# A change to a kernel

A Trainium2 kernel in raw Bass. Each change is traced through the code before it is run; then its result is given, and at the end why.

## The inputs

From the reference program:

~~~python
D_MODEL = 1024
BATCH = 1
SEQ = 512
DEPTH = 2
DEC_BATCH = 1
DEC_SEQ = 64
PAST_LEN = 256
CHUNK = 64
N_MIXERS = 2
N_LAYERS_A = (DEPTH + 1) // 2
N_LAYERS_B = DEPTH // 2
HEAD_DIM = 64
N_HEADS_A = 16
N_KV_A = 4
GQA_REP = N_HEADS_A // N_KV_A
N_IDX_HEADS = 8
IDX_DIM = 64
IDX_ROPE_DIM = 32
TOPK_CAP = 256
N_HEADS_B = 16
D_FF = -(-8 * D_MODEL // (3 * 256)) * 256
ROPE_THETA = 10000.0
QBLOCK = 128
EPS = 1e-6
FORGET_BIAS_MEAN = 3.0
A_WIDTHS = (N_HEADS_A * HEAD_DIM, N_KV_A * HEAD_DIM, N_KV_A * HEAD_DIM, N_IDX_HEADS * IDX_DIM, IDX_DIM, N_IDX_HEADS)
A_IN = sum(A_WIDTHS)
B_INNER = N_HEADS_B * HEAD_DIM
B_WIDTHS = (B_INNER, B_INNER, B_INNER, B_INNER, N_HEADS_B)
B_IN = sum(B_WIDTHS)
kernel_name = "dsa_fox_streaming_encoder_step"
_drawn_inputs = setup_inputs
def setup_inputs(seed: int = 0) -> dict:
    key = jax.random.key(seed)
    ks = jax.random.split(key, 24)
    def nrm(k, shape, s):
        return jax.random.normal(k, shape, jnp.float32) * s
    d = D_MODEL
    return {
        "x_prompt": nrm(ks[0], (BATCH, SEQ, d), 1.0),
        "x_sample": nrm(ks[1], (DEC_BATCH, DEC_SEQ, d), 1.0),
        "cache_a_k": nrm(ks[2], (N_LAYERS_A, DEC_BATCH, PAST_LEN, N_KV_A, HEAD_DIM), 1.0),
        "cache_a_v": nrm(ks[3], (N_LAYERS_A, DEC_BATCH, PAST_LEN, N_KV_A, HEAD_DIM), 1.0),
        "cache_a_kidx": nrm(ks[4], (N_LAYERS_A, DEC_BATCH, PAST_LEN, IDX_DIM), 1.0),
        "cache_b_k": nrm(ks[5], (N_LAYERS_B, DEC_BATCH, PAST_LEN, N_HEADS_B, HEAD_DIM), 1.0),
        "cache_b_v": nrm(ks[6], (N_LAYERS_B, DEC_BATCH, PAST_LEN, N_HEADS_B, HEAD_DIM), 1.0),
        "cache_b_logf": jax.nn.log_sigmoid(FORGET_BIAS_MEAN + nrm(ks[7], (N_LAYERS_B, DEC_BATCH, PAST_LEN, N_HEADS_B), 1.0)),
        "c_prompt": nrm(ks[8], (BATCH, d), 1.0),
        "c_sample": nrm(ks[9], (DEC_BATCH, d), 1.0),
        "w_ada": nrm(ks[10], (DEPTH, d, 6 * d), 0.5 * d ** -0.5),
        "b_ada": nrm(ks[11], (DEPTH, 6 * d), 0.01),
        "g_mix": 1.0 + nrm(ks[12], (DEPTH, d), 0.02),
        "g_ffn": 1.0 + nrm(ks[13], (DEPTH, d), 0.02),
        "w_in_a": nrm(ks[14], (N_LAYERS_A, d, A_IN), d ** -0.5),
        "w_out_a": nrm(ks[15], (N_LAYERS_A, N_HEADS_A * HEAD_DIM, d), (N_HEADS_A * HEAD_DIM) ** -0.5),
        "w_in_b": nrm(ks[16], (N_LAYERS_B, d, B_IN), d ** -0.5),
        "b_forget": FORGET_BIAS_MEAN + nrm(ks[17], (N_LAYERS_B, N_HEADS_B), 0.1),
        "w_out_b": nrm(ks[18], (N_LAYERS_B, B_INNER, d), B_INNER ** -0.5),
        "w_ffn_in": nrm(ks[19], (DEPTH, d, 2 * D_FF), d ** -0.5),
        "w_ffn_out": nrm(ks[20], (DEPTH, D_FF, d), D_FF ** -0.5),
        "w_ada_final": nrm(ks[21], (d, 2 * d), 0.5 * d ** -0.5),
        "b_ada_final": nrm(ks[22], (2 * d,), 0.01),
        "g_final": 1.0 + nrm(ks[23], (d,), 0.02),
    }
def setup_inputs(seed=0):
    import zlib
    import numpy as np
    out = dict(_drawn_inputs(seed))
    spreads = {}
    factors = {'cache_b_k': 4.822,
     'cache_b_v': 3.725,
     'cache_b_logf': 8.0,
     'b_ada': 3.345,
     'g_mix': 2.806,
     'g_ffn': 7.159,
     'b_ada_final': 4.275,
     'g_final': 3.028}
    for name, (base, spread) in spreads.items():
        noise = np.random.default_rng([zlib.crc32(name.encode()), seed]).standard_normal(out[name].shape)
        drawn = base * np.exp(spread * noise) if base else spread * noise
        out[name] = __import__('jax').numpy.asarray(drawn.astype(out[name].dtype))
    for name, factor in factors.items():
        out[name] = (out[name] * factor).astype(out[name].dtype)
    return out
~~~

## The kernel

This version passes the check below. Parts that the changes do not touch are left out, as marked.

~~~python
from contextlib import ExitStack
import numpy as np
import concourse.bass as bass
from concourse import mybir
from concourse.alu_op_type import AluOpType as ALU
F32 = mybir.dt.float32
F32R = mybir.dt.float32r
BF16 = mybir.dt.bfloat16
ACT = mybir.ActivationFunctionType
ds = bass.ds
P = 128
D = 1024
NP_, NS = 512, 64
TOK = NP_ + NS
# ... lines 15 to 17 left out
HD = 64
KT = D // P
NQT = NP_ // P
PAIRS = 8
NG = 4
DFF = 2816
HT = DFF // P // 2
# ... lines 25 to 29 left out
WCOL = HT * P
# ... lines 31 to 34 left out
U_KIW = 0
U_QI = 1
# ... lines 37 to 39 left out
U_OA = U_Q + PAIRS
U_F0 = U_OA + KT
FFN_N = 2 * HT + KT
U_FG = U_F0 + 2 * FFN_N
U_B = U_FG + 1
U_OB = U_B + 4 * PAIRS
U_F1 = U_OB + KT
# ... lines 47 to 51 left out
T_A = 27
T_LF = T_A + 9 * PAIRS // 2
T_B0 = T_LF + 1
T_LFO = T_B0 + 2
T_B = T_B0 + 5
ACT_N0, ACT_N1, ACT_N2, ACT_OB, ACT_N3 = (KT * i for i in range(5))
# ... lines 58 to 82 left out
def encoder_step(nc, i, o):
    ctx = ExitStack()
    with ctx:
        def sem(name):
            return ctx.enter_context(nc.semaphore(name))
        def sb(name, shape, dt=F32, scope=ctx):
            return scope.enter_context(nc.sbuf_tensor(name, shape, dt))
        x = sb("x", [P, KT, TOK])
        act_hi = sb("act_hi", [P, KT, TOK], F32R)
        act_lo = sb("act_lo", [P, KT, TOK], F32R)
# ... lines 93 to 123 left out
        sb("norm_pad", [P, 2 * HT * TOK + 2 * TOK - KT * TOK - 10 * 512], scope=s)
# ... lines 125 to 130 left out
        hid_hi = sb("hid_hi", [P, HT, TOK], F32R, scope=s)
        hid_lo = sb("hid_lo", [P, HT, TOK], F32R, scope=s)
# ... lines 133 to 174 left out
        pTs_a = sb("pTs_a", [P, 3, P], scope=b)
        ada_raw2 = sb("ada_raw2", [P, 2048], scope=b)
        b.close()
        a.close()
        b = ExitStack()
        fw = ExitStack()
# ... lines 181 to 186 stand in the diff
        one_row = sb("one_row", [16, 512], scope=fw)
        lfc = sb("lfc", [P, 2, 16], scope=fw)
        lf_tok = sb("lf_tok", [P, 5, 16], scope=fw)
        fw.close()
        pr_b = sb("pr_b", [P, PR[4]], scope=b)
# ... lines 192 to 198 stand in the diff
        vTb_b = sb("vTb_b", [P, TOK], scope=b)
        kout_b = sb("kout_b", [P, 5, P], scope=b)
        kc_b = sb("kc_b", [P, 2, 2, P], scope=b)
        bk = sb("bk", [P, 2, 2, NK], scope=b)
        gsig = sb("gsig", [P, 2, TOK], scope=b)
        b.close()
        lin = ctx.enter_context(nc.psum_tensor("lin", [P, 2, 2, 512], F32))
        S = ctx.enter_context(nc.psum_tensor("S", [P, 2, 512], F32))
# ... lines 207 to 217 left out
        mm_done = sem("mm_done")
        lin_free = [sem("lin_free0"), sem("lin_free1")]
# ... lines 220 to 223 left out
        t_ready, t_free = sem("t_ready"), sem("t_free")
# ... lines 225 to 241 left out
        z_done, lf_act, lf_dve = sem("z_done"), sem("lf_act"), sem("lf_dve")
# ... lines 243 to 259 left out
        def _(sp):
# ... lines 261 to 291 left out
            def w_load(u, src, kt, cols, it=0, per=0):
                if u >= 2:
                    sp.wait_ge(wlo_done, per * it + u - 1)
                sp.dma_start(w_raw[:, u % 2, 0:kt * cols].rearrange("p (t n) -> p t n", t=kt),
                             src.rearrange("(t p) n -> p t n", p=P)).then_inc(raw_in[u % 2], 16)
            wa = i["w_in_a"][0]
            w_load(U_KIW, wa[:, 2048:2120], KT, 72)
            for j in range(4):
                w_load(U_QI + j, wa[:, 1536 + j * P:1536 + (j + 1) * P], KT, P)
# ... lines 301 to 321 left out
            def out_loads(u0, w, kt, done=0):
                with sp.Fori(0, KT // 2 - done) as it:
                    for r in range(2):
                        w_load(u0 + 2 * done + r, w[:, ds((2 * it + 2 * done + r) * P, P)], kt, P, it, 2)
            def ffn_half_loads(layer, half, u0):
                wi, wo = i["w_ffn_in"][layer], i["w_ffn_out"][layer]
                t0 = half * HT
                def tile(u, t, it, per):
                    w_load(u, wi[:, ds(t * P, P)], KT, P, it, per)
                    w_load(u + 1, wi[:, ds(t * P + DFF, P)], KT, P, it, per)
                with sp.Fori(0, HT) as it:
                    tile(u0, it + t0, it, 2)
                out_loads(u0 + 2 * HT, wo[half * WCOL:(half + 1) * WCOL, :], HT)
# ... lines 335 to 347 left out
            ffn_half_loads(0, 0, U_F0)
            ffn_half_loads(0, 1, U_F0 + FFN_N)
            wb = i["w_in_b"][0]
            w_load(U_FG, wb[:, 4096:4112], KT, 16)
            w_load(U_B, wb[:, 0:P], KT, P)
            sp.wait_ge(act_ready, ACT_N2 + KT)
            sp.dma_start(lfc[:, :, :], i["cache_b_logf"][0, 0].rearrange("(t p) h -> p t h", p=P)).then_inc(lfc_in, 16)
            def kv_cache_load(par, pair, it=0, guard=True):
                if guard:
                    sp.wait_ge(pv_done, 8 * it + guard)
                cols = ds(pair * P, P)
                sp.dma_start(kc_b[:, par, :, :],
                             i["cache_b_k"][0, 0].rearrange("(t p) h d -> p t (h d)", p=P)[:, :, cols])\
                  .then_inc(kvc_in[par], 16)
                sp.dma_start(vS_b[:, par, 4:6, :],
                             i["cache_b_v"][0, 0].rearrange("(t p) h d -> p t (h d)", p=P)[:, :, cols])\
# ... lines 364 to 371 left out
            for c in range(1, 4):
                w_load(U_B + c, wb[:, c * D:c * D + P], KT, P)
            w_load(U_B + 4, wb[:, P:2 * P], KT, P)
            sp.wait_ge(lf_dve, LF_CUM)
# ... lines 376 to 380 left out
            for c in range(1, 4):
                w_load(U_B + 4 + c, wb[:, c * D + P:c * D + 2 * P], KT, P)
            with sp.Fori(0, PAIRS // 2 - 1) as it:
                for r in range(2):
                    pair = 2 * it + r + 2
                    for c in range(4):
                        w_load(U_B + 8 + 4 * r + c, wb[:, ds(pair * P + c * D, P)], KT, P, it, 8)
# ... lines 388 to 391 left out
            ffn_half_loads(1, 0, U_F1)
            ffn_half_loads(1, 1, U_F1 + FFN_N)
# ... lines 394 to 402 left out
        def _(pe):
            def lin_part(u, part, kt, m, hi, lo, it=0, per=0, ready=None, some=None):
                steps = [(p, t) for p in range(3) for t in range(kt)]
                if part is not None:
                    a, b = ((0, 6), (6, 9), (9, 12), (0, 4), (4, 8), (8, 12))[part]
                    steps = steps[a * kt // 4:b * kt // 4]
                if some is not None:
                    steps = some
                if steps[0] == (0, 0):
                    pe.wait_ge(whi_done, per * it + u + 1)
                    if u >= 2:
                        pe.wait_ge(lin_free[u % 2], (per // 2) * it + u // 2)
                for p, t in steps:
                    if (p, t) == (1, 0):
                        pe.wait_ge(wlo_done, per * it + u + 1)
                    if ready is not None and p != 1:
                        have, base = ready[p // 2]
                        pe.wait_ge(have, base + t + 1)
                    w = (w_lo if p == 1 else w_hi)[:, u % 2, t * m:(t + 1) * m]
                    for h in range(2):
                        tok = slice(h * HALF, (h + 1) * HALF)
                        last = nc.tensor.matmul(lin[0:m, u % 2, h, 0:HALF], w, (lo if p == 2 else hi)[:, t, tok],
                                                start=(p == 0 and t == 0), stop=(p == 2 and t == kt - 1))
# ... lines 426 to 432 stand in the diff
            def linear(u, kt=KT, m=P, it=0, per=0, ready=None, hi=act_hi, lo=act_lo):
                lin_part(u, None, kt, m, hi, lo, it, per, ready)
            def t_use(n, it=0, per=0):
                if n >= 1:
                    pe.wait_ge(t_free, per * it + n)
            def ada_step(n, first=False):
# ... lines 439 to 505 left out
            def rope_perm(u):
                r = rope_of(u)
                pe.wait_ge(raw_done, r + 1)
                rows, pm = (64, perm_i[0:64, 0:64]) if u == U_KIW else (P, perm_i if u < U_K else perm_q)
# ... lines 510 to 521 left out
            after_norm(U_KIW, 72, ACT_N0)
            rope_perm(U_KIW)
            linear(U_QI + 1)
            rope_perm(U_QI)
            linear(U_QI + 2)
            rope_perm(U_QI + 1)
# ... lines 528 to 536 left out
            linear(U_QI + 3)
            rope_perm(U_QI + 2)
            linear(U_K)
            rope_perm(U_QI + 3)
# ... lines 541 to 553 left out
            for j, u in enumerate((U_K + 1, U_V, U_V + 1, U_Q)):
                idx_unit(4 * j)
                lin_part(u, 0, KT, P, act_hi, act_lo)
                idx_unit(4 * j + 1)
                lin_part(u, 1, KT, P, act_hi, act_lo)
                idx_unit(4 * j + 2)
                lin_part(u, 2, KT, P, act_hi, act_lo)
# ... lines 561 to 585 left out
            def s_unit(k, par, n, it, per, qS, kS, ready, forget):
                for q, v in ready:
# ... lines 588 to 625 left out
            def pv_unit(k, n, pair, t, it, per, tper, pT, pTs, vS, split, so_col=0):
# ... lines 627 to 629 left out
                if k == 0:
                    for b in range(3):
                        w = P if b < 2 else NS
                        for e in range(2):
                            v = vS[0:w, 4 + b, 64 * e:64 * e + 64] if split else vS[0:w, 4 + b, :]
# ... lines 635 to 637 left out
                for b in range(k + 1):
                    for e in range(2):
                        v = vS[:, b, 64 * e:64 * e + 64] if split else vS[:, b, :]
# ... lines 641 to 722 left out
            def out_linear(u0, kt, ready, hi, lo, rest=None):
                for r in range(2):
                    lin_part(u0 + r, None, kt, P, hi, lo, ready=ready if r == 0 else None, some=rest if r == 0 else None)
                with pe.Fori(0, KT // 2 - 1) as it:
                    for r in range(2):
                        linear(u0 + 2 + r, kt, P, it, 2, None, hi, lo)
            def ffn_half(u0, act_base, hid_base):
                done = 0
                if act_base is not None:
                    after_norm(u0, P, act_base)
                    done = 1
                with pe.Fori(0, HT - done) as it:
                    for g in range(2):
                        linear(u0 + 2 * done + g, it=it, per=2)
                out_linear(u0 + 2 * HT, HT, ((hid_ready, hid_base),) * 2, hid_hi, hid_lo)
            out_linear(U_OA, KT, ((ohi_done, 0), (olo_done, 0)), act_hi, act_lo)
            norm_sums(1)
            ffn_half(U_F0, ACT_N1, 0)
            ffn_half(U_F0 + FFN_N, None, HT)
            norm_sums(2)
            after_norm(U_FG, 16, ACT_N2)
            pe.wait_ge(lfc_in, 16)
            t_use(T_LF)
# ... lines 746 to 769 left out
            linear(U_B + 1)
            linear(U_B + 2)
            k_tokens(0, 0, U_B + 1, T_B0)
            k_tokens(1, 0, U_B + 1, T_B0)
            pe.wait_ge(lf_dve, LF_DONE)
            t_use(T_LFO)
            for t in range(5):
                w = P if t < 4 else NS
                last = nc.tensor.transpose(T[0:w, t * 16:(t + 1) * 16], lb[:, t * P:t * P + w], ident[0:16, 0:16])
            last.then_inc(t_ready, 1)
            s_unit(0, 0, 32, 0, 8, qS_b[:, 0, :], kS_b[:, 0, :],
                   [(lin_free[U_B % 2], free_count(U_B)), (t_free, T_B0 + 2)], True)
            linear(U_B + 3)
            v_tokens(0, U_B + 2, T_B0 + 3)
            v_tokens(1, U_B + 2, T_B0 + 3)
# ... lines 785 to 789 left out
            def ob_early(c):
                lin_part(U_OB, None, KT, P, act_hi, act_lo, ready=split_ready(ACT_OB), some=OB_STEPS[3 * c:3 * c + 3])
            def b_body(it, last_turn):
                for r in range(2):
                    nxt = not (last_turn and r == 1)
                    for k in range(4):
                        n = 32 + 4 * r + k
                        u = U_B + 4 * (r + 1) + k
# ... lines 798 to 803 left out
                        if not (last_turn and r == 1 and k == 3):
                            k2, r2 = (k + 1) % 4, r + (k == 3)
                            ready = []
                            if k2 == 0:
                                ready = b_ready(U_B + 4 * r2, r2 % 2, 1 + r2 // 2, it, 8)
                                ready.append((t_free, 26 * it + T_B + 13 * r + 9))
                            s_unit(k2, r2 % 2, n + 1, it, 8, qS_b[:, r2 % 2, :], kS_b[:, r2 % 2, :], ready, True)
                        t_unit(k, 1, r, n, t + 1, it, 8, 26, pr_b, ps_b)
                        if nxt:
                            lin_part(u, 0, KT, P, act_hi, act_lo, it, 8)
# ... lines 814 to 816 left out
                        for half in range(2 if nxt else 0):
# ... lines 818 to 821 left out
                            lin_part(u, 1 + half, KT, P, act_hi, act_lo, it, 8)
# ... lines 823 to 825 left out
            out_linear(U_OB, KT, split_ready(ACT_OB), act_hi, act_lo, [(p, KT - 1) for p in range(3)])
            norm_sums(3)
            ffn_half(U_F1, ACT_N3, 2 * HT)
            ffn_half(U_F1 + FFN_N, None, 3 * HT)
# ... lines 830 to 840 left out
        def _(act):
            A = nc.scalar.activation
            def split_hi(u, n, it=0, per=0):
                act.wait_ge(raw_in[u % 2], 16 * ((per // 2) * it + u // 2 + 1))
                if u >= 2:
                    act.wait_ge(mm_done, per * it + u - 1)
                A(w_hi[:, u % 2, 0:n], w_raw[:, u % 2, 0:n], ACT.Copy).then_inc(whi_done, 1)
# ... lines 848 to 859 left out
            def norm(nz, act_base, between=None):
                A(root[:, 5:6], eps[:, 0:1], ACT.Sqrt)
                act.wait_ge(ss_done, nz + 1)
                A(root[:, 0:5], S[:, 0, 0:5], ACT.Sqrt, scale=1.0 / D, bias=eps[:, 0:1]).then_inc(root_done, 1)
                if between is not None:
                    between()
                for kt in range(KT):
                    act.wait_ge(y_done, KT * nz + kt + 1)
                    dst = act_hi if act_base is not None else fo
                    for c0, c1, st in ((0, NP_, 0), (NP_, TOK, 1)):
                        last = A(dst[:, kt, c0:c1], fo[:, kt, c0:c1], ACT.Identity, bias=mods[:, SHIFT[nz] + kt, st:st + 1])
                    last.then_inc(acthi_done if act_base is not None else f_done, 1)
            def ada_evac(b):
                act.wait_ge(ada_used, KT * (b + 1))
                if b >= 1:
                    act.wait_ge(t_ready, T_ADA[b - 1] + 1)
                A(ada_row[:, :], O[:, :], ACT.Copy).then_inc(ada_row_done, 1)
            act.wait_ge(ones_done, 2)
# ... lines 878 to 884 stand in the diff
                if r >= 2:
                    act.wait_ge(rope_done, r - 1)
                rows = 64 if u == U_KIW else P
                A(halves(rawb[0:rows, r % 2, :]), lin[0:rows, u % 2, :, 0:HALF], ACT.Copy).then_inc(raw_done, 1)
            def perm_evac(u):
                r = rope_of(u)
                act.wait_ge(perm_done, r + 1)
                rows = 64 if u == U_KIW else P
# ... lines 893 to 906 left out
                            last = A(kT4[64 * half:64 * half + 64, 2 * j + e, d0:d0 + c1 - c0],
                                     kR[64 * e:64 * e + 64, c0:c1], ACT.Copy)
                last.then_inc(kdup_done, 1)
            def token_major_evac(dst, cols, t0):
                act.wait_ge(t_ready, t0 + 1)
                A(dst[:, 0:4, cols], T[:, :].rearrange("p (t c) -> p t c", t=4), ACT.Copy).then_inc(t_free, 1)
# ... lines 913 to 920 stand in the diff
            split_hi(U_QI + 1, N)
            raw_evac(U_QI)
            split_hi(U_QI + 2, N)
            perm_evac(U_QI)
            raw_evac(U_QI + 1)
            act.wait_ge(rope_done, 1)
            A(kiT[64:P, 0:NP_], kiT[0:64, 0:NP_], ACT.Copy)
            A(kiT[64:P, NP_ + PAST:NK], kiT[0:64, NP_ + PAST:NK], ACT.Copy).then_inc(kidup_done, 1)
            split_hi(U_QI + 3, N)
            perm_evac(U_QI + 1)
            raw_evac(U_QI + 2)
# ... lines 932 to 940 left out
            split_hi(U_K, N)
            perm_evac(U_QI + 2)
            raw_evac(U_QI + 3)
            split_hi(U_K + 1, N)
            perm_evac(U_QI + 3)
# ... lines 946 to 954 left out
            for j in range(4):
                idx_relu(4 * j)
                split_hi(nxt[j], N)
# ... lines 958 to 981 left out
            for j in range(1, PAIRS):
                if j + 1 < PAIRS:
                    split_hi(U_Q + j + 1, N)
                else:
                    split_hi(U_OA, N)
                perm_evac(U_Q + j - 1)
                raw_evac(U_Q + j)
                if j == 3:
                    ada_evac(1)
            perm_evac(U_Q + PAIRS - 1)
            ada_evac(2)
# ... lines 993 to 1037 left out
            A(act_hi[:, PAIRS - 1, :], qo[:, PAIRS - 1, :], ACT.Copy).then_inc(ohi_done, 1)
            def o_hi(first, end):
# ... lines 1040 to 1042 left out
                for kt in range(first, end):
                    A(act_hi[:, kt, :], qo[:, kt, :], ACT.Copy).then_inc(acthi_done, 1)
            def out_stage(u0, n, n_next, nz=None):
                def tile(r, it, per, cols, more=True):
                    if more:
                        split_hi(u0 + r + 1, cols, it, per)
                    if nz is not None:
                        act.wait_ge(lin_free[(u0 + r) % 2], (per // 2) * it + free_count(u0 + r))
                        square(nz, r, it, per)
                with act.Fori(0, KT // 2 - 1) as it:
                    for r in range(2):
# ... lines 1054 to 1062 stand in the diff
                    A(halves(sg[:, :]), lin[:, u % 2, :, 0:HALF], ACT.Silu).then_inc(lin_free[u % 2], 1)
                    split_hi(u + 2, n2, it, per)
# ... lines 1065 to 1085 stand in the diff
            A(eb[:, :], eb[:, :], ACT.Exp, scale=-1.0).then_inc(lf_act, 1)
            act.wait_ge(lf_dve, 1)
            A(lb[:, :], ub[:, :], ACT.Ln).then_inc(lf_act, 1)
            def q_evac(par, u, it=0, per=0):
                act.wait_ge(mm_done, per * it + u + 1)
                A(halves(qS_b[:, par, :]), lin[:, u % 2, :, 0:HALF], ACT.Copy).then_inc(lin_free[u % 2], 1)
            def v_evac_b(u, it=0, per=0):
# ... lines 1093 to 1097 left out
            def k_tokens_evac(par, pair, t, sent, it=0, tper=0):
# ... lines 1099 to 1106 left out
                cols = ds(pair * P, P)
                act.dma_start(o["b_k_p"][0, 0].rearrange("(t p) h d -> p t (h d)", p=P)[:, :, cols], kout_b[:, 0:4, :])\
                    .then_inc(kv_sent, 16)
                act.dma_start(o["b_k_s"][0, 0].rearrange("p h d -> p (h d)")[:, cols], kout_b[0:NS, 4, :])\
                    .then_inc(kv_sent, 16)
            def v_tokens_evac(par, pair, t, it=0, tper=0):
                act.wait_ge(t_ready, tper * it + t + 1)
                A(vS_b[:, par, 0:3, :], T[:, 0:3 * P].rearrange("p (t c) -> p t c", t=3), ACT.Copy).then_inc(t_free, 1)
                act.wait_ge(t_ready, tper * it + t + 2)
                A(vS_b[:, par, 3, :], T[:, 0:P], ACT.Copy)
                A(vS_b[0:NS, par, 6, :], T[0:NS, P:2 * P], ACT.Copy).then_inc(t_free, 1)
                act.wait_ge(t_free, tper * it + t + 2)
                cols = ds(pair * P, P)
                act.dma_start(o["b_v_p"][0, 0].rearrange("(t p) h d -> p t (h d)", p=P)[:, :, cols],
# ... lines 1121 to 1127 stand in the diff
            A(kS_b[:, 0, 0:HALF], lin[:, (U_B + 1) % 2, 0, 0:HALF], ACT.Copy)
            A(kS_b[:, 0, HALF:NP_], lin[:, (U_B + 1) % 2, 1, 0:NP_ - HALF], ACT.Copy)
            A(kS_b[:, 0, NP_ + PAST:NK], lin[:, (U_B + 1) % 2, 1, NP_ - HALF:HALF], ACT.Copy)\
                .then_inc(lin_free[(U_B + 1) % 2], 1)
            split_hi(U_B + 3, N)
            v_evac_b(U_B + 2)
            k_tokens_evac(0, 0, T_B0, None)
            split_hi(U_B + 4, N)
# ... lines 1136 to 1144 left out
            g_evac(0, U_B + 3)
            v_tokens_evac(0, 0, T_B0 + 3)
            def b_body(it, last_turn):
                for r in range(2):
                    nxt = not (last_turn and r == 1)
                    for k in range(4):
                        n = 32 + 4 * r + k
                        u = U_B + 4 * (r + 1) + k
# ... lines 1153 to 1164 left out
                        if nxt:
                            split_hi(u + 1, N, it, 8)
# ... lines 1167 to 1171 left out
                            if k == 3:
                                v_tokens_evac(par2, pair2, T_B + 13 * r + 11, it, 26)
                                g_evac(par2, u, it, 8)
            with act.Fori(0, PAIRS // 2 - 1) as it:
                b_body(it, False)
            b_body(PAIRS // 2 - 1, True)
# ... lines 1178 to 1185 stand in the diff
                w = P if j % 5 < 4 else NS
                act.wait_ge(y_ready, j + 1)
                A(y_tok[0:w, j, :], y_bank[j % 6][0:w, :], ACT.Copy).then_inc(y_free[1], 1)
        @block.gpsimd
        def _(pool):
            TT, TS, CP = nc.gpsimd.tensor_tensor, nc.gpsimd.tensor_scalar, nc.gpsimd.tensor_copy
            def split_lo(u, n, it=0, per=0):
                pool.wait_ge(whi_done, per * it + u + 1)
                TT(w_lo[:, u % 2, 0:n], w_raw[:, u % 2, 0:n], w_hi[:, u % 2, 0:n].bitcast(F32), ALU.subtract)\
# ... lines 1195 to 1202 left out
            def sum_square(nz, m, it=0, per=0):
                pool.wait_ge(sq_done, per * it + KT * nz + m + 1)
                pool.wait_ge(ssq_done, per * it + KT * nz + m + 1)
                TT(ssq[:, :], ssq[:, :], sq[:, m % 2, :], ALU.add).then_inc(ssq_done, 1)
# ... lines 1207 to 1210 left out
            def rope(u):
# ... lines 1212 to 1216 left out
                TT(par, par, tables[:, 1, :], ALU.mult).then_inc(rope_step, 1)
                TT(raw, raw, tables[:, 0, :], ALU.mult).then_inc(rope_step, 1)
# ... lines 1219 to 1227 left out
                TT(dst, raw, par, ALU.add).then_inc(rope_done, 1)
            N = KT * P
            split_lo(U_KIW, KT * 72)
            split_lo(U_QI, N)
            split_lo(U_QI + 1, N)
            split_lo(U_QI + 2, N)
            split_lo(U_QI + 3, N)
# ... lines 1235 to 1249 left out
            def split_pair(r, it):
                pool.wait_ge(o_free, 2 * it + r + 1)
                pair = ds(2 * it + r, 1)
                CP(act_hi[:, pair, :], qo[:, pair, :]).then_inc(ohi_done, 1)
                pool.wait_ge(ohi_done, 2 * it + r + 1)
                TT(act_lo[:, pair, :], qo[:, pair, :], act_hi[:, pair, :].bitcast(F32), ALU.subtract).then_inc(olo_done, 1)
# ... lines 1256 to 1263 left out
            def out_stage(u0, n, n_next, nz=None):
                def tile(r, it, per, cols, more=True):
                    if more:
                        split_lo(u0 + r + 1, cols, it, per)
                    if nz is not None and r < KT - 1:
                        sum_square(nz, r, it, per)
# ... lines 1270 to 1275 left out
                tile(KT - 1, 0, 0, n_next, bool(n_next))
            def ffn_half(u0, n_next, nz=None):
                with pool.Fori(0, HT - 1) as it:
                    for g in range(2):
                        split_lo(u0 + g + 1, N, it, 2)
                split_lo(u0 + 2 * HT - 1, N)
                split_lo(u0 + 2 * HT, HT * P)
                out_stage(u0 + 2 * HT, HT * P, n_next, nz)
# ... lines 1284 to 1286 left out
            ffn_half(U_F0, N)
            ffn_half(U_F0 + FFN_N, KT * 16, 2)
            for c in range(5):
                split_lo(U_B + c, N)
            def b_body(it, last_turn):
                for r in range(2):
                    for k in range(4):
                        if not (last_turn and r == 1):
                            split_lo(U_B + 4 * (r + 1) + k + 1, N, it, 8)
# ... lines 1296 to 1298 left out
            for kt in range(KT - 1):
                pool.wait_ge(acthi_done, ACT_OB + kt + 1)
                TT(act_lo[:, kt, :], qo[:, kt, :], act_hi[:, kt, :].bitcast(F32), ALU.subtract).then_inc(act_ready, 1)
# ... lines 1302 to 1304 left out
            ffn_half(U_F1, N)
            ffn_half(U_F1 + FFN_N, 0, 4)
        @block.vector
        def _(dve):
# ... lines 1309 to 1331 left out
            def ada_mods(b, t):
                dve.wait_ge(t_ready, t + 1)
                V.tensor_tensor(mods[:, 16 * b:16 * b + 16, :].rearrange("p (j c) s -> p j c s", j=4),
                                T[:, :].rearrange("p (c j s) -> p j c s", c=4, j=4)[:, :, :, 0:2],
                                vecs[:, 16 * b:16 * b + 16].rearrange("p (j c a) -> p j c a", j=4, a=1)
                                .broadcast_to([P, 4, 4, 2]), ALU.add).then_inc(t_free, 1)
            def multiplier(nz, t):
                dve.wait_ge(t_free, t + 1)
                V.tensor_scalar(mulA[:, nz, :, :], mods[:, SCALE[nz]:SCALE[nz] + KT, :], 1.0, None, ALU.add)\
# ... lines 1341 to 1343 left out
                V.tensor_tensor(mulA[:, nz, :, :], mulA[:, nz, :, :],
                                gains[:, GAIN[nz]:GAIN[nz] + KT].rearrange("p (k a) -> p k a", a=1)
                                .broadcast_to([P, KT, 2]), ALU.mult).then_inc(muls_step, 1)
                muls[0] += 1
                dve.wait_ge(muls_step, muls[0])
            def norm(nz, act_base, between=None):
                dve.wait_ge(root_done, nz + 1)
                V.reciprocal(rstd[:, :], root[:, 0:5]).then_inc(rstd_done, 1)
                if between is not None:
                    between()
                dve.wait_ge(rstd_spread, nz + 1)
                parts = ((0, NP_, 0, S[:, 1, :]), (NP_, TOK, 1, S[:, 0, 2 * P - NS:2 * P]))
                for kt in range(KT):
                    for c0, c1, st, r in parts:
                        last = V.scalar_tensor_tensor(fo[:, kt, c0:c1], x[:, kt, c0:c1], mulA[:, nz, kt, st:st + 1], r,
                                                      ALU.mult, ALU.mult)
                    last.then_inc(y_done, 1)
                if act_base is None:
                    return
                for kt in range(KT):
                    dve.wait_ge(acthi_done, act_base + kt + 1)
                    for c0, c1, st, _ in parts:
                        last = V.scalar_tensor_tensor(act_lo[:, kt, c0:c1], fo[:, kt, c0:c1],
                                                      mods[:, SHIFT[nz] + kt, st:st + 1],
                                                      act_hi[:, kt, c0:c1].bitcast(F32), ALU.add, ALU.subtract)
                    last.then_inc(act_ready, 1)
            norm(0, ACT_N0, lambda: (ada_mods(0, T_ADA0), multiplier(0, T_ADA0)))
            for r, u in enumerate((U_KIW, U_QI, U_QI + 1, U_QI + 2, U_QI + 3)):
                if u == U_KIW:
                    dve.wait_ge(const_in, 32)
                dve.wait_ge(lin_free[u % 2], free_count(u))
                rows = 64 if u == U_KIW else P
                raw, par = rawb[0:rows, r % 2, :], permb[0:rows, r % 2, :]
                V.tensor_tensor(par, par, tables[0:rows, 3, :], ALU.mult).then_inc(ropev_step, 1)
                V.tensor_tensor(raw, raw, tables[0:rows, 2, :], ALU.mult).then_inc(ropev_step, 1)
                dve.wait_ge(ropev_step, 2 * r + 2)
                if u == U_KIW:
                    V.tensor_tensor(kiT[0:64, 0:NP_], raw[:, 0:NP_], par[:, 0:NP_], ALU.add)
                    V.tensor_tensor(kiT[0:64, NP_ + PAST:NK], raw[:, NP_:TOK], par[:, NP_:TOK], ALU.add)\
                        .then_inc(rope_done, 1)
                else:
                    V.tensor_tensor(qiT[:, u - U_QI, :], raw, par, ALU.add).then_inc(rope_done, 1)
            for n in range(16):
# ... lines 1387 to 1390 left out
                for e in range(2):
                    w = wi_t[0:rows, tt, 2 * j + e:2 * j + e + 1]
                    if j == 0 and e == 0:
                        V.tensor_scalar(dst, rel[0:rows, 0, 0:nk], w, None, ALU.mult).then_inc(sc_step, 1)
                    else:
                        dve.wait_ge(sc_step, 2 * n + e)
                        V.scalar_tensor_tensor(dst, rel[0:rows, e, 0:nk], w, dst, ALU.mult, ALU.add)\
# ... lines 1398 to 1404 left out
            def top_round(use, base, it):
# ... lines 1406 to 1408 left out
                dve.wait_ge(top_step, 2 * m * it + base + m)
# ... lines 1410 to 1413 left out
                dve.wait_ge(top_step, 2 * m * it + base + 2 * m)
# ... lines 1415 to 1418 left out
            V.tensor_scalar(sc[:, P:SOFF], sc[:, P:SOFF], TAKEN, NEG, ALU.not_equal, ALU.mult)
            V.memset(sc[:, 0:P], 0.0).then_inc(mask_done, 1)
            V.tensor_scalar(sc[0:NS, SOFF:], sc[0:NS, SOFF:], TAKEN, NEG, ALU.not_equal, ALU.mult).then_inc(mask_done, 1)
# ... lines 1422 to 1425 left out
            def max_unit(k, n, it, per, pr, ps, bias, bias_s, bank):
# ... lines 1427 to 1429 left out
                def one(out, in0, in1, acc):
                    return V.tensor_tensor_reduce(out=out, in0=in0, in1=in1, scale=-QSCALE, scalar=3.4e38,
                                                  op0=ALU.add, op1=ALU.min, accum_out=acc)
# ... lines 1433 to 1439 left out
            def norm_unit(k, n, it, per, pr, ps):
                dve.wait_ge(exp_done, per * it + n + 1)
                w = 3 if k == 0 else 2
                V.reciprocal(rinv[:, k, 0:w], rowsum[:, k, 0:w]).then_inc(rinv_done, 1)
                dve.wait_ge(rinv_done, per * it + n + 1)
                for e in range(2):
                    last = V.tensor_scalar(probs(pr, k, e), probs(pr, k, e), rinv[:, k, e:e + 1], None, ALU.mult)
                if k == 0:
                    last = V.tensor_scalar(ps[:, :], ps[:, :], rinv[:, 0, 2:3], None, ALU.mult)
# ... lines 1449 to 1474 left out
            def stage_v(group, it=0):
                if group >= 1:
                    dve.wait_ge(pv_done, 8 * it + 8 * group)
                cols = ds((it + group) * HD, HD)
                V.tensor_copy(vS_a[:, 0:6, :], v4[:, 0:6, cols])
                V.tensor_copy(vS_a[0:NS, 6, :], v4[0:NS, 6, cols]).then_inc(v_staged, 1)
            def a_body(it, last_turn):
# ... lines 1482 to 1495 left out
                V.tensor_tensor(mods[:, ds(16 * it + 48, 16), :].rearrange("p (j c) s -> p j c s", j=4),
                                T[:, :].rearrange("p (c j s) -> p j c s", c=4, j=4)[:, :, :, 0:2],
                                vecs[:, ds(16 * it + 48, 16)].rearrange("p (j c a) -> p j c a", j=4, a=1)
                                .broadcast_to([P, 4, 4, 2]), ALU.add).then_inc(t_free, 1)
# ... lines 1500 to 1503 left out
            V.tensor_tensor(par, par, tables[:, 1, :], ALU.mult).then_inc(ropev_step, 1)
            V.tensor_tensor(raw, raw, tables[:, 0, :], ALU.mult).then_inc(ropev_step, 1)
            dve.wait_ge(ropev_step, 12)
            dve.wait_ge(rope_done, rope_of(u))
            V.tensor_tensor(qo[:, PAIRS - 1, :], raw, par, ALU.add).then_inc(rope_done, 1)
# ... lines 1509 to 1524 left out
            V.tensor_tensor(act_lo[:, PAIRS - 1, :], qo[:, PAIRS - 1, :], act_hi[:, PAIRS - 1, :].bitcast(F32),
                            ALU.subtract).then_inc(olo_done, 1)
            def residual(u0, gate):
                with dve.Fori(0, KT // 2) as it:
                    for r in range(2):
                        u = u0 + r
                        m = 2 * it + r
                        dve.wait_ge(mm_done, 2 * it + u + 1)
                        for h, c0, c1, st in ((0, 0, HALF, 0), (1, HALF, NP_, 0), (1, NP_, TOK, 1)):
                            dst = x[:, ds(m, 1), c0:c1].rearrange("p a c -> p (a c)")
                            last = V.scalar_tensor_tensor(dst, lin[:, u % 2, h, c0 - h * HALF:c1 - h * HALF],
                                                          mods[:, ds(m + gate, 1), st:st + 1].rearrange("p a c -> p (a c)"),
                                                          dst, ALU.mult, ALU.add)
                        last.then_inc(lin_free[u % 2], 1)
            def ffn_half(u0, hid_base, gate):
                with dve.Fori(0, HT) as it:
                    dve.wait_ge(mm_done, 2 * it + u0 + 2)
                    dve.wait_ge(lin_free[u0 % 2], it + free_count(u0))
                    V.tensor_tensor(hf[:, :].rearrange("p (h t) -> p h t", h=2), sg[:, :].rearrange("p (h t) -> p h t", h=2),
                                    lin[:, (u0 + 1) % 2, :, 0:HALF], ALU.mult).then_inc(lin_free[(u0 + 1) % 2], 1)
                    dve.wait_ge(hidhi_done, it + hid_base + 1)
                    V.tensor_tensor(hid_lo[:, ds(it, 1), :].rearrange("p a c -> p (a c)"), hf[:, :],
                                    hid_hi[:, ds(it, 1), :].rearrange("p a c -> p (a c)").bitcast(F32), ALU.subtract)\
                        .then_inc(hid_ready, 1)
                residual(u0 + 2 * HT, gate)
            residual(U_OA, 16)
            norm(1, ACT_N1)
            ffn_half(U_F0, 0, 40)
            ffn_half(U_F0 + FFN_N, HT, 40)
            for nz, bt in ((2, 3), (3, 5), (4, 6)):
                multiplier(nz, T_ADA[bt])
            norm(2, ACT_N2)
            steps = [0]
            def chain(ins):
                ins.then_inc(lf_dve, 1)
                steps[0] += 1
                dve.wait_ge(lf_dve, steps[0])
# ... lines 1562 to 1578 stand in the diff
            chain(V.tensor_copy(lfs[:, PAST:], lb[:, NP_:TOK]))
            dve.wait_ge(t_free, T_LF + 1)
            chain(V.tensor_tensor_scan(cum[:, 0:NP_], one_row[:, 0:NP_], lb[:, 0:NP_], 0.0, ALU.mult, ALU.add))
            chain(V.tensor_tensor_scan(cum[:, NP_:], one_row[:, 0:PAST + NS], lfs[:, :], 0.0, ALU.mult, ALU.add))
            chain(V.tensor_scalar(cum[:, :], cum[:, :], -1.0 / QSCALE, None, ALU.mult))
            assert steps[0] == LF_CUM
# ... lines 1585 to 1590 left out
            def gate(par, u, it=0, per=0):
                dve.wait_ge(lin_free[u % 2], (per // 2) * it + free_count(u))
                V.tensor_scalar(gsig[:, par, :], gsig[:, par, :], 1.0, None, ALU.add).then_inc(gsig_step, 1)
            def gate_piece(r, piece, it):
                if piece == 0:
                    dve.wait_ge(gsig_step, 12 * it + 6 * r + 1)
                cols = slice(NP_, TOK) if piece == 0 else slice((piece - 1) * P, piece * P)
                V.reciprocal(gsig[:, r, cols], gsig[:, r, cols]).then_inc(gsig_step, 1)
# ... lines 1599 to 1602 left out
            def b_body(it, last_turn):
                for r in range(2):
                    nxt = not (last_turn and r == 1)
                    for k in range(4):
                        n = 32 + 4 * r + k
                        u = U_B + 4 * (r + 1) + k
# ... lines 1609 to 1619 left out
                        if k == 0:
# ... lines 1621 to 1623 left out
                            V.tensor_tensor(qo[:, ds(pair, 1), NP_:TOK].rearrange("p a c -> p (a c)"), T[:, 0:NS],
                                            gsig[:, r, NP_:TOK], ALU.mult).then_inc(t_free, 1)
                        gate_piece(r, k + 1, it)
                        if k == 3:
                            dve.wait_ge(gsig_step, 12 * it + 6 * r + 6)
                            dve.wait_ge(pv_done, 8 * it + n + 1)
                            V.tensor_tensor(qo[:, ds(pair, 1), 0:NP_].rearrange("p a c -> p (a c)"), O[:, :],
                                            gsig[:, r, 0:NP_], ALU.mult).then_inc(o_free, 1)
# ... lines 1632 to 1639 left out
            gate(0, U_B + 3)
# ... lines 1641 to 1645 left out
            V.tensor_tensor(act_lo[:, KT - 1, :], qo[:, KT - 1, :], act_hi[:, KT - 1, :].bitcast(F32), ALU.subtract)\
                .then_inc(act_ready, 1)
            residual(U_OB, 64)
            norm(3, ACT_N3)
            ffn_half(U_F1, 2 * HT, 88)
            ffn_half(U_F1 + FFN_N, 3 * HT, 88)
            norm(4, None)
            for j in range(0, 10, 2):
                w = P if j % 5 < 4 else NS
                dve.wait_ge(y_ready, j + 1)
                V.tensor_copy(y_tok[0:w, j, :], y_bank[j % 6][0:w, :]).then_inc(y_free[0], 1)
T_ADA = [T_ADA0, T_ADA1, T_ADA2] + [T_A + 9 * j + 8 for j in range(4)]
SHIFT = [0, 24, 48, 72, 96]
# ... lines 1659 to 1665 stand in the diff
        "w_out_b", "w_ffn_in", "w_ffn_out", "w_ada_final", "b_ada_final", "g_final"]
_OUTS = [("y_p", (1, 512, 1024)), ("y_s", (1, 64, 1024)),
         ("a_k_p", (1, 1, 512, 4, 64)), ("a_v_p", (1, 1, 512, 4, 64)), ("kidx_p", (1, 1, 512, 64)),
         ("b_k_p", (1, 1, 512, 16, 64)), ("b_v_p", (1, 1, 512, 16, 64)), ("b_lf_p", (1, 1, 512, 16)),
         ("a_k_s", (1, 1, 64, 4, 64)), ("a_v_s", (1, 1, 64, 4, 64)), ("kidx_s", (1, 1, 64, 64)),
         ("b_k_s", (1, 1, 64, 16, 64)), ("b_v_s", (1, 1, 64, 16, 64)), ("b_lf_s", (1, 1, 64, 16))]
def kernel(**inputs):
# ... lines 1673 to 1676 left out
    for name in _INS:
        arr = np.ascontiguousarray(inputs[name])
        arrays[f"in_{name}"] = arr
        ins[name] = nc.dram_tensor(f"in_{name}", arr.shape, mybir.dt.from_np(arr.dtype), kind="ExternalInput").ap()
    consts = host_constants()
    arrays["in_consts"] = consts
    ins["consts"] = nc.dram_tensor("in_consts", consts.shape, F32, kind="ExternalInput").ap()
# ... lines 1684 to 1688 left out
~~~

## The check

Each version is built for the chip and then run in the instruction-level simulator with its race detector on. The run must end, and the outputs must be finite and agree with the reference within bounds. A version can fail by a data race, a semaphore race, a deadlock, NaN or inf, wrong values, a read of memory that it has not written, or a refusal by the build. The simulator fills memory that was never written with NaN and refuses most reads of bytes that still belong to an earlier tile.

## Change 1, to the kernel above

~~~diff
--- before.py
+++ after.py
@@ -181,6 +181,7 @@
         zb = sb("zb", [16, TOK], scope=fw)
         eb = sb("eb", [16, TOK], scope=fw)
         ub = sb("ub", [16, TOK], scope=fw)
+        rb = sb("rb", [16, TOK], scope=fw)
         lb = sb("lb", [16, TOK], scope=fw)
         lfs = sb("lfs", [16, PAST + NS], scope=fw)
         cum = sb("cum", [16, NK], scope=fw)
@@ -192,7 +193,7 @@
         ps_b = sb("ps_b", [P, PAST + NS], scope=b)
         pT_b = sb("pT_b", [P, 2, 512], scope=b)
         pTs_b = sb("pTs_b", [P, 3, P], scope=b)
-        sb("forget_pad", [P, 64], scope=b)
+        sb("forget_pad", [P, 64 + TOK], scope=b)
         qS_b = sb("qS_b", [P, 2, TOK], scope=b)
         kS_b = sb("kS_b", [P, 2, NK], scope=b)
         vS_b = sb("vS_b", [P, 2, 7, P], scope=b)
@@ -426,7 +427,10 @@
                 if steps[-1] == (2, kt - 1):
                     last.then_inc(mm_done, 1)
             def after_norm(u, m, base):
-                for p, v, cols in ((0, u, m), (1, u, m), (0, u + 1, P), (1, u + 1, P), (2, u, m), (2, u + 1, P)):
+                for kt in range(KT):
+                    lin_part(u, None, KT, m, act_hi, act_lo, ready=split_ready(base), some=[(0, kt)])
+                    lin_part(u + 1, None, KT, P, act_hi, act_lo, some=[(0, kt)])
+                for p, v, cols in ((1, u, m), (1, u + 1, P), (2, u, m), (2, u + 1, P)):
                     lin_part(v, 3 + p, KT, cols, act_hi, act_lo, ready=split_ready(base) if v == u else None)
             def split_ready(base):
                 return (acthi_done, base), (act_ready, base)
@@ -878,7 +882,8 @@
             act.wait_ge(t_free, T_KC)
             for kt in range(KT):
                 square(0, kt)
-            norm(0, ACT_N0, lambda: (ada_evac(0), split_hi(U_KIW, KT * 72)))
+            N = KT * P
+            norm(0, ACT_N0, lambda: (ada_evac(0), split_hi(U_KIW, KT * 72), split_hi(U_QI, N)))
             def raw_evac(u):
                 r = rope_of(u)
                 act.wait_ge(mm_done, u + 1)
@@ -913,8 +918,6 @@
                 row = 4 if dst is kout else 6
                 act.wait_ge(t_ready, t0 + 2)
                 A(dst[0:NS, row, cols], T[0:NS, 0:P], ACT.Copy).then_inc(t_free, 1)
-            N = KT * P
-            split_hi(U_QI, N)
             raw_evac(U_KIW)
             A(halves(vTb[64:72, :]), lin[64:72, 0, :, 0:HALF], ACT.Copy)
             perm_evac(U_KIW)
@@ -1054,9 +1057,10 @@
                         tile(r, it, 2, n)
                 tile(KT - 2, 0, 0, n)
                 tile(KT - 1, 0, 0, n_next, bool(n_next))
-            def ffn_half(u0, hid_base, n_next, nz=None):
-                def tile(j, u, it, per, n2=N):
-                    split_hi(u + 1, N, it, per)
+            def ffn_half(u0, hid_base, n_next, nz=None, ahead=False):
+                def tile(j, u, it, per, n2=N, split=True):
+                    if split:
+                        split_hi(u + 1, N, it, per)
                     act.wait_ge(mm_done, per * it + u + 1)
                     if u != U_F0:
                         act.wait_ge(hid_ready, (per // 2) * it + hid_base + j)
@@ -1065,21 +1069,21 @@
                     act.wait_ge(lin_free[(u + 1) % 2], (per // 2) * it + free_count(u + 1))
                     A(hid_hi[:, ds(it + j, 1), :], hf[:, :].rearrange("p (a c) -> p a c", a=1), ACT.Copy)\
                         .then_inc(hidhi_done, 1)
-                tile(0, u0, 0, 0)
+                tile(0, u0, 0, 0, split=not ahead)
                 with act.Fori(0, HT - 2) as it:
                     tile(1, u0 + 2, it, 2)
                 tile(HT - 1, u0 + 2 * HT - 2, 0, 0, HT * P)
                 out_stage(u0 + 2 * HT, HT * P, n_next, nz)
             act.wait_ge(out_sent, 16 * 6)
             out_stage(U_OA, N, N, 1)
-            norm(1, ACT_N1)
-            ffn_half(U_F0, 0, N)
+            norm(1, ACT_N1, lambda: split_hi(U_F0 + 1, N))
+            ffn_half(U_F0, 0, N, ahead=True)
             ffn_half(U_F0 + FFN_N, HT, KT * 16, 2)
-            norm(2, ACT_N2)
-            split_hi(U_B, N)
+            norm(2, ACT_N2, lambda: split_hi(U_B, N))
             act.wait_ge(mm_done, U_FG + 1)
             A(halves(zb[:, :]), lin[0:16, U_FG % 2, :, 0:HALF], ACT.Identity, bias=bias_f[:, 0:1])\
                 .then_inc(lin_free[U_FG % 2], 1)
+            split_hi(U_B + 1, N)
             act.wait_ge(lin_free[U_FG % 2], free_count(U_FG))
             A(eb[:, :], zb[:, :], ACT.Abs).then_inc(lf_act, 1)
             act.wait_ge(lf_act, 1)
@@ -1121,7 +1125,7 @@
                               vS_b[:, par, 0:4, :]).then_inc(kv_sent, 16)
                 act.dma_start(o["b_v_s"][0, 0].rearrange("p h d -> p (h d)")[:, cols], vS_b[0:NS, par, 6, :])\
                     .then_inc(kv_sent, 16)
-            split_hi(U_B + 1, N)
+            act.wait_ge(t_ready, T_LF + 1)
             q_evac(0, U_B)
             split_hi(U_B + 2, N)
             act.wait_ge(mm_done, U_B + 2)
@@ -1178,8 +1182,8 @@
             o_hi(KT - 1, KT)
             act.wait_ge(kv_sent, 16 * 4 * PAIRS)
             out_stage(U_OB, N, N, 3)
-            norm(3, ACT_N3)
-            ffn_half(U_F1, 2 * HT, N)
+            norm(3, ACT_N3, lambda: split_hi(U_F1 + 1, N))
+            ffn_half(U_F1, 2 * HT, N, ahead=True)
             ffn_half(U_F1 + FFN_N, 3 * HT, 0, 4)
             norm(4, None)
             for j in range(1, 10, 2):
@@ -1562,17 +1566,15 @@
             dve.wait_ge(lf_act, 2)
             chain(V.tensor_scalar(ub[:, :], eb[:, :], 1.0, None, ALU.add))
             chain(V.memset(one_row[:, :], 1.0))
+            chain(V.tensor_scalar(rb[:, :], ub[:, :], -1.0, None, ALU.add))
+            chain(V.scalar_tensor_tensor(rb[:, :], rb[:, :], 0.0, rb[:, :], ALU.is_equal, ALU.add))
+            chain(V.reciprocal(rb[:, :], rb[:, :]))
+            chain(V.tensor_tensor(rb[:, :], rb[:, :], eb[:, :], ALU.mult))
+            chain(V.scalar_tensor_tensor(eb[:, :], ub[:, :], 1.0, eb[:, :], ALU.is_equal, ALU.mult))
             dve.wait_ge(lf_act, 3)
-            chain(V.tensor_scalar(ub[:, :], ub[:, :], -1.0, None, ALU.add))
-            chain(V.tensor_tensor(lb[:, :], lb[:, :], eb[:, :], ALU.mult))
-            chain(V.scalar_tensor_tensor(lb[:, :], ub[:, :], 0.0, lb[:, :], ALU.is_equal, ALU.add))
-            chain(V.scalar_tensor_tensor(ub[:, :], ub[:, :], 0.0, ub[:, :], ALU.is_equal, ALU.add))
-            chain(V.reciprocal(ub[:, :], ub[:, :]))
-            chain(V.tensor_tensor(lb[:, :], lb[:, :], ub[:, :], ALU.mult))
-            chain(V.scalar_tensor_tensor(ub[:, :], lb[:, :], 1.0, eb[:, :], ALU.is_equal, ALU.mult))
-            chain(V.scalar_tensor_tensor(eb[:, :], lb[:, :], 1.0, lb[:, :], ALU.not_equal, ALU.mult))
-            chain(V.tensor_tensor(eb[:, :], eb[:, :], ub[:, :], ALU.add))
-            chain(V.scalar_tensor_tensor(lb[:, :], zb[:, :], 0.0, eb[:, :], ALU.min, ALU.subtract))
+            chain(V.tensor_tensor(lb[:, :], lb[:, :], rb[:, :], ALU.mult))
+            chain(V.tensor_tensor(lb[:, :], lb[:, :], eb[:, :], ALU.add))
+            chain(V.scalar_tensor_tensor(lb[:, :], zb[:, :], 0.0, lb[:, :], ALU.min, ALU.subtract))
             assert steps[0] == LF_DONE
             dve.wait_ge(t_ready, T_LF + 1)
             V.tensor_copy(lfs[:, 0:PAST], T[0:16, 0:PAST]).then_inc(t_free, 1)
@@ -1659,7 +1661,7 @@
 SCALE = [8, 32, 56, 80, 104]
 GAIN = [0, 16, 8, 24, 32]
 N_OUT_A = 8
-LF_DONE, LF_CUM = 12, 16
+LF_DONE, LF_CUM = 10, 14
 KVC_ROUND = {U_B + 1: 1, U_B + 5: 1, U_B + 9: 2}
 _INS = ["x_prompt", "x_sample", "cache_a_k", "cache_a_v", "cache_a_kidx", "cache_b_k", "cache_b_v", "cache_b_logf",
         "c_prompt", "c_sample", "w_ada", "b_ada", "g_mix", "g_ffn", "w_in_a", "w_out_a", "w_in_b", "b_forget",
~~~

### Trace

1. The hunks in order.
 - A new `rb` [16, TOK] in scope `fw`, between `ub` and `lb`.
 - `forget_pad` grows by TOK columns, which moves `qS_b` and what follows.
 - `after_norm` interleaves pass 0 of units u and u+1 by kt; it touches `lin`, `whi_done`, `wlo_done`, `lin_free`, `acthi_done`, `act_ready`.
 - `split_hi(U_QI)` moves into the `between` of `norm(0)`, and `N` moves up.
 - `ffn_half` on ACT gains `ahead`, with `split_hi(U_F0 + 1)` and `split_hi(U_F1 + 1)` moved into `between`.
 - `split_hi(U_B)` moves into `norm(2)`, and `split_hi(U_B + 1)` moves to just after the `zb` evacuation.
 - A new ACT wait `t_ready >= T_LF + 1` stands before `q_evac(0, U_B)`.
 - The forget-gate chain is rewritten over `eb`, `ub`, `rb`, `lb`; `LF_DONE, LF_CUM` become 10, 14.

2. Layout of `fw` against `b`. In words per partition, the old `fw` is 4*576 + 320 + 832 + 512 + 32 + 80 = 4080, and the new one is 4656. New offsets: zb 0, eb 576, ub 1152, rb 1728, lb 2304, lfs 2880, cum 3200, one_row 4032, lfc 4544, lf_tok 4576 to 4656. In `b`, `PR` is in lines left out; two heads times (1+2+3+4)*128 would be 2560. Then ps_b is 2560 to 2880, pT_b to 3904, pTs_b to 4288, pad to 4928. Whatever `PR[4]` is, both sides grow by exactly 576, so the distance from the end of `lf_tok` to `qS_b` is unchanged. Growth is 2304 bytes per partition; the total cannot be formed from the printed lines.

3. Do the shifted overlaps open a race? On that layout `ps_b` now lies over columns 256 to 575 of `lb`. The late readers of `lb` are the DVE scans and the PE transposes `nc.tensor.transpose(T[0:w, ...], lb[...])`. The first `ps_b` writer is unit 32's softmax, which needs the scores of `s_unit(0, 0, 32, ...)`, issued on PE after those transposes. The tensor-engine page of the Trainium skill states that matmuls start and complete in program order, and a transpose is a matmul there. So the score signal follows the `lb` reads, while the scans run earlier behind `chain` waits. `cum` now lies under pT_b and pTs_b instead of ps_b and pT_b. Those are filled after the softmax, later than the old overlap. Its reader, lines 376 to 380, is left out. `lfc` and `lf_tok` now sit in the pad alone.

4. Do the moved buffers meet older contents? `zb` is written after `mm_done >= U_FG + 1`. PE reached that increment only after `(2, t)` with `act_ready >= ACT_N2 + t + 1` for t up to 7, so the norm, and the FFN's use of `hid_hi` before it, are over. The cache DMAs follow `sp.wait_ge(act_ready, ACT_N2 + KT)`. Both guards cover the region by time, so a 576-word shift does not escape them.

5. `after_norm` by hand. At kt=0, `lin_part(u, ..., some=[(0, 0)])` waits `whi_done >= u+1`, `lin_free`, and `acthi_done >= base+1`. Then unit u+1 waits `whi_done >= u+2` and its own `lin_free`. At kt=3 only `acthi_done >= base+4` is waited for, and u+1 follows it in PE order. At kt=7 it is `base+8`. Then part 4 is steps 8 to 15, all (1, t); part 5 is 16 to 23, all (2, t). Every step runs once, and `mm_done` comes at (2, 7), first for u, then u+1, as counted before. The two open groups use `lin[.., u % 2, h, ..]`; each h is one 2 KiB bank, so the four banks are distinct and no `start` clears another group's bits.

6. Can PE's early wait on `whi_done >= u+2` lock? ACT must issue `split_hi(u+1)` before its own wait for `mm_done >= u+1`, and each caller does, even before its `acthi` loop.
 - U_KIW: `split_hi(U_QI)` has u=1, so only `raw_in[1] >= 16`, and its load has no guard.
 - U_F0: `split_hi(U_F0 + 1)` waits `mm_done >= U_F0`, the last out unit, finished before the norm. Its load waits `wlo_done >= U_F0`, met by the split of unit U_F0-1.
 - U_FG: `split_hi(U_B)` waits `mm_done >= U_B - 1 = U_FG`, again already done.
 - U_F1 repeats the U_F0 case.
 The `lin_free` counts are those of the residuals, which DVE finishes before its norm. No cycle.

7. Is any split done twice or dropped? With `ahead=True`, tile 0 skips `split_hi(u0+1)` and still does `split_hi(u0+2)`; tile 1 does u0+3. The halves at `+ FFN_N` keep the default and split their own u0+1. Thus `whi_done` rises once per unit, in order. Overwriting `w_hi` is safe for the pool's reader too: PE waited `wlo_done` of the old unit before completing it.

8. `split_hi(U_B + 1)` before Abs: it waits `mm_done >= U_B = U_FG + 1`, met one line above by the `zb` wait. Its raw load follows `w_load` with `wlo_done >= U_B`, met by the split of U_FG. The SP wait printed between is `act_ready`, which does not need the logf chain; lines 364 to 371 are left out. The wait `lf_dve, LF_CUM` stands after those loads. No printed wait makes this circular.

9. The new ACT wait: `t_ready >= T_LF + 1`. PE gets there after `after_norm(U_FG, ...)`, `lfc_in` and `t_use(T_LF)`; the transposes are in lines 746 to 769. The printed conditions rest on an SP load and earlier evacuations, and ACT by then has finished Ln. DVE waits on the same value itself. It adds only a delay.

10. The gate arithmetic. With e = exp(-|z|) and u = 1+e: rb = u-1, plus 1 where it is 0, inverted, times e. Then eb = e where u equals 1, else 0. lb = ln(u)*rb + eb. For u≠1 this is ln(u)*e/(u-1); for u=1 it is ln(1)*e + e, about e. The last line gives min(z,0) - lb, the log sigmoid. No division by zero occurs.

11. Races in the chain. ACT's `A(lb[:, :], ub[:, :], ACT.Ln)` waits `lf_dve >= 1` and reads `ub` while DVE writes only `one_row`, `rb` and `eb`. The Exp that wrote `eb` is covered by `lf_act >= 2`, and `lb` is touched after `lf_act >= 3`. `rb` is written from `ub` before its first read. Every step waits on its predecessor through `chain`. Operands all start at partition 0 in SBUF, so the different-quadrant hang on the vector-engine page of the Trainium skill does not apply.

12. Counts: ub 1, one_row 2, five rb/eb steps to 7, three lb steps to 10, matching `LF_DONE`. Then the lfs copy 11, two scans 13, scale 14, matching `LF_CUM`. PE and SP use the names.

13. Weighing: nothing certain or possible was found in printed lines. The riskiest new access is the `ps_b` write over the tail of `lb`, closed by `s_unit(0, 0, 32, ...)` standing after the `lb` transposes on PE. The remainder is the unseen space total and lines 364 to 380. The forecast is that the version passes.

Verdict before the run: it passes the check (chance of passing: 86 in 100).

### Result

The version passed the check.

## Why change 1 passed

A near version failed with a data race:

~~~text
RaceCondition: Single-core race (core 0)
WRITE(qS_b) without proper synchronization with prior op WRITE(one_row) which is DVE instruction #792, but this WRITE is only synchronized with DVE instructions through #791.
Prior Instruction I-9556 : DVE Memset wait:S[lf_dve]>=1 out=[dt.float32@one_row_set:[[512, 16], [1, 512]]] mode=Const constant=1065353216  update:S[lf_dve]++1
Current Instruction I-7329 : ACT Activation wait:S[mm_done]>=87 out=[dt.float32@qS_b_set:[[1152, 128], [1, 576]]] in=[dt.float32@lin_set:[[2048, 128], [512, 2], [1, 288]], 0, 1, 0] func=ActivationFunctionType.Copy  update:S[lin_free0]++1
~~~

From that version to this one:

~~~diff
--- before.py
+++ after.py
@@ -194,5 +194,5 @@
         pT_b = sb("pT_b", [P, 2, 512], scope=b)
         pTs_b = sb("pTs_b", [P, 3, P], scope=b)
-        sb("forget_pad", [P, 64], scope=b)
+        sb("forget_pad", [P, 64 + TOK], scope=b)
         qS_b = sb("qS_b", [P, 2, TOK], scope=b)
         kS_b = sb("kS_b", [P, 2, NK], scope=b)
~~~

The weakest place is `q_evac(0, U_B)`, ACT's early write of `qS_b`. Scope `fw` shares memory with `b`, and ACT's waits before that write cover little of DVE's forget-gate chain: `lf_dve >= 1` before `Ln`, then `t_ready >= T_LF + 1`.

Adding `rb` moves `one_row` from words 3456–3967 to 4032–4543. If `PR[4]` is 2560 (not printed), `qS_b` would stay at 4352 with a 64-word pad and overlap `one_row`. `sb("forget_pad", [P, 64 + TOK], scope=b)` puts it at 4928, beyond the end of `lf_tok` at 4656. Whatever `PR[4]` is, the old gap is kept (272 words on that figure).

The near version differs only in the pad, and its message names this pair: ACT's `qS_b` write against DVE #792, the memset of `one_row`, with ACT ordered only through #791. That fits the code: #791 is the `ub` step that raises `lf_dve` to 1, and the memset is the next link, which ACT does not wait for before this write. In the kernel before the change, on the same figure, `qS_b` (4352) already lay beyond `fw` (end 4080), so the lack of a wait did no harm.

The rule, from the message, is that two engines' writes to the same bytes need a semaphore order; here separate addresses remove the need. Chip behaviour: not run.

The trace in hindsight. The forecast was right. Step 2 decided it: with `rb` and the pad both adding 576 words, "the distance from the end of `lf_tok` to `qS_b` is unchanged". It never said why that matters, namely that ACT writes `qS_b` with no wait for the `one_row` memset, and step 13 named the `ps_b` write over `lb` instead. Step 3's list of late `lb` readers omits the copy `lb[:, NP_:TOK]` into `lfs`, which `chain` also orders.

The sums 4080 and 4656 and the counts 10 and 14 recount correctly. Step 2's absolute offsets guess `PR[4]`; steps 3, 8 and 9 lean partly on left-out lines. The pass settles the space doubt and, for the simulator, the left-out SP loads.

To carry over. When a buffer is added to a scope whose memory a later scope reuses, recompute which early writes of the later scope now land on the older buffers, and check that each such writer is ordered after the last access there or, for a buffer that stands behind the padding, that the padding grew by the same amount.
